# A change to a kernel

A Trainium2 kernel in Tile for eight cores. Each change is traced through the code before it is run; then its result is given, and at the end why.

## The inputs

From the reference program:

~~~python
D_MODEL = 1024
BATCH = 1
SEQ = 1024
DEPTH = 1
N_MIXERS = 2
MLSTM_HEADS = 4
MLSTM_DQK = D_MODEL // (2 * MLSTM_HEADS)
MLSTM_DV = D_MODEL // MLSTM_HEADS
MLSTM_QK = MLSTM_HEADS * MLSTM_DQK
MLSTM_V = MLSTM_HEADS * MLSTM_DV
MLSTM_IN = 2 * MLSTM_QK + 2 * MLSTM_V + 2 * MLSTM_HEADS
CHUNK = 64
SCONV_WIDTH = D_MODEL
CONV_K = 3
D_FF = 2816
EPS = 1e-6
kernel_name = "xlstm_shortconv_convffn_hybrid"
_drawn_inputs = setup_float32
def setup_float32(seed: int = 0) -> dict:
    key = jax.random.key(0)
    ks = jax.random.split(key, 24)
    f32 = jnp.float32
    def nrm(k, shape, scale):
        return jax.random.normal(k, shape, f32) * scale
    def gain(k, shape):
        return 1.0 + 0.02 * jax.random.normal(k, shape, f32)
    b_i = 0.1 * jax.random.normal(ks[3], (MLSTM_HEADS,), f32)
    b_f = 3.0 + 0.5 * jax.random.normal(ks[4], (MLSTM_HEADS,), f32)
    return {
        "x": jax.random.normal(ks[0], (BATCH, SEQ, D_MODEL), f32),
        "l0_norm_mix": gain(ks[1], (D_MODEL,)),
        "l0_mlstm_w_in": nrm(ks[2], (D_MODEL, MLSTM_IN), D_MODEL ** -0.5),
        "l0_mlstm_b_gates": jnp.concatenate([b_i, b_f]),
        "l0_mlstm_head_norm": gain(ks[5], (MLSTM_HEADS, MLSTM_DV)),
        "l0_mlstm_w_out": nrm(ks[6], (MLSTM_V, D_MODEL), MLSTM_V ** -0.5),
        "l0_norm_ffn": gain(ks[7], (D_MODEL,)),
        "l0_ffn_w_up": nrm(ks[8], (D_MODEL, 2 * D_FF), D_MODEL ** -0.5),
        "l0_ffn_conv_w": nrm(ks[9], (CONV_K, 2 * D_FF), CONV_K ** -0.5),
        "l0_ffn_conv_b": nrm(ks[10], (2 * D_FF,), 0.02),
        "l0_ffn_w_down": nrm(ks[11], (D_FF, D_MODEL), D_FF ** -0.5),
        "l1_norm_mix": gain(ks[12], (D_MODEL,)),
        "l1_sconv_w_in": nrm(ks[13], (D_MODEL, 3 * SCONV_WIDTH), D_MODEL ** -0.5),
        "l1_sconv_conv_w": nrm(ks[14], (CONV_K, SCONV_WIDTH), CONV_K ** -0.5),
        "l1_sconv_conv_b": nrm(ks[15], (SCONV_WIDTH,), 0.02),
        "l1_sconv_w_out": nrm(ks[16], (SCONV_WIDTH, D_MODEL), SCONV_WIDTH ** -0.5),
        "l1_norm_ffn": gain(ks[17], (D_MODEL,)),
        "l1_ffn_w_up": nrm(ks[18], (D_MODEL, 2 * D_FF), D_MODEL ** -0.5),
        "l1_ffn_conv_w": nrm(ks[19], (CONV_K, 2 * D_FF), CONV_K ** -0.5),
        "l1_ffn_conv_b": nrm(ks[20], (2 * D_FF,), 0.02),
        "l1_ffn_w_down": nrm(ks[21], (D_FF, D_MODEL), D_FF ** -0.5),
        "final_norm": gain(ks[22], (D_MODEL,)),
    }
def setup_float32(seed=0):
    import zlib
    import numpy as np
    out = dict(_drawn_inputs(seed))
    spreads = {}
    factors = {'l0_mlstm_head_norm': 5.104,
     'l0_norm_ffn': 4.199,
     'l0_ffn_conv_b': 4.31,
     'final_norm': 2.818}
    for name, (base, spread) in spreads.items():
        noise = np.random.default_rng([zlib.crc32(name.encode()), seed]).standard_normal(out[name].shape)
        drawn = base * np.exp(spread * noise) if base else spread * noise
        out[name] = __import__('jax').numpy.asarray(drawn.astype(out[name].dtype))
    for name, factor in factors.items():
        out[name] = (out[name] * factor).astype(out[name].dtype)
    return out
def setup_inputs():
    return {k: jnp.asarray(v).astype(jnp.bfloat16) for k, v in setup_float32(0).items()}
~~~

## The kernel

This version passes the check below.

~~~python
from concourse import mybir, bass
from concourse.libnrt import PhysicalAddress, get_dma_mask_from_physical, logical_to_physical_core_id
from concourse.masks import make_identity
BF = mybir.dt.bfloat16
F32 = mybir.dt.float32
ALU = mybir.AluOpType
ACT = mybir.ActivationFunctionType
EPS = 1e-6
FF = 2816
Q = FF // 4
def input_shard_spec():
    quarter = ("core_b", "hbm")
    return {"x": (None, "core_a", None), "l0_mlstm_head_norm": (quarter, None)}
def _arms(tc):
    for arm in tc.SwitchCoreId([mybir.EngineType.Pool], n=512):
        lg = arm.logical
        base = lg - lg % 8
        phys = [logical_to_physical_core_id(base + r, arm.node_id_4, trn_type="TRN2") for r in range(8)]
        yield lg % 8, phys
def _send(tc, cc, sem, plan):
    for r, phys in _arms(tc):
        todo = plan(r)
        taken = 0
        transfers = []
        for dst_rank, n_eng, pieces in todo:
            legal = get_dma_mask_from_physical(phys[r], phys[dst_rank]) & ~taken
            engines = [e for e in range(16) if legal >> e & 1][:n_eng]
            assert len(engines) == n_eng
            mask = sum(1 << e for e in engines)
            taken |= mask
            pa = PhysicalAddress.from_phys(phys[dst_rank])
            transfers.append(bass.RemoteDMATransfer(
                dma_engine_mask=mask,
                pieces=[([src], [bass.Dst(dst, rid=pa.rid, pnc=pa.pnc, write_sem=sem.sem)]) for src, dst in pieces],
            ))
        if transfers:
            cc.remote_dma_fused(transfers)
def kernel(tc, ins, outs):
    nc = tc.nc
    out = outs[0]
    x = ins["x"]
    w_in = ins["l0_mlstm_w_in"]
    w_up = ins["l0_ffn_w_up"]
    w_down = ins["l0_ffn_w_down"]
    V, S, G, T, Y = nc.vector, nc.scalar, nc.gpsimd, nc.tensor, nc.sync
    with (
        tc.sbuf_pool(name="const", bufs=1) as cp,
        tc.sbuf_pool(name="work", bufs=2) as wk,
        tc.psum_pool(name="ps", bufs=8) as pp,
    ):
        def ps(name="ps"):
            return pp.tile([128, 512], F32, name=name, tag="ps")
        xr = cp.tile([128, 4, 1024], BF, name="xr", tag="A1")
        nhalf = cp.tile([128, 4], F32, name="nhalf")
        V.memset(nhalf[:], -0.5)
        rq = cp.tile([128, 8], F32, name="rq")
        grw = cp.tile([8, 128], BF, name="grw")
        S.dma_start(out=grw[:], in_=ins["l0_norm_mix"].rearrange("(k p) -> k p", p=128))
        S.activation(rq[0:1, 0:1], nhalf[0:1, 0:1], ACT.Softplus)
        for a in range(4):
            Y.dma_start(out=xr[:, a, :], in_=x[0, a * 128:(a + 1) * 128, :])
        wv = w_in.rearrange("(k p) c -> p k c", p=128)
        wg = cp.tile([128, 8, 8], BF, name="wg")
        Y.dma_start(out=wg[:], in_=wv[:, :, 3072:3080])
        hq = nc.sync.partition_id() % 4
        pidv = nc.vector.partition_id()
        hv = pidv % 4
        def rsqrt(dst, src, n):
            V.tensor_scalar(out=dst, in0=src, scalar1=EPS, scalar2=None, op0=ALU.add)
            G.tensor_tensor(out=dst, in0=dst, in1=nhalf[0:n, 0:dst.shape[1]], op=ALU.pow)
        stR = cp.tile([128, 260], BF, name="stR")
        hsR = [cp.tile([128, 4, 2, 64], BF, name=f"hsR{j}") for j in range(2)]
        x2R = [cp.tile([128, 4, 8, 64], BF, name=f"x2R{j}") for j in range(2)]
        haR = cp.tile([128, 16], BF, name="haR")
        acR = [cp.tile([128, 22, 64 + 2 * j], BF, name=f"acR{j}") for j in range(2)]
        gaR = [cp.tile([128, 4, 1024], BF, name=f"gaR{j}") for j in range(2)]
        gaX = cp.tile([2, 1024], BF, name="gaX")
        shared = [gaX[:], stR[:], haR[:]] + [t[:] for t in hsR + x2R + acR + gaR]
        idb = cp.tile([128, 128], BF, name="idb")
        make_identity(nc, idb[:])
        idf = cp.tile([128, 128], F32, name="idf")
        make_identity(nc, idf[:])
        onesf = cp.tile([128, 128], F32, name="onesf")
        V.memset(onesf[:], 1.0)
        onesn = cp.tile([128, 128], BF, name="onesn")
        V.memset(onesn[:], 1.0 / 1024.0)
        zrow = cp.tile([128, 512], BF, name="zrow")
        V.memset(zrow[:], 0.0)
        triu = cp.tile([128, 128], F32, name="triu")
        G.affine_select(out=triu[:], in_=onesf[:], pattern=[[1, 128]], compare_op=ALU.is_ge, fill=0.0, base=0, channel_multiplier=-1)
        nflag = cp.tile([128, 8], F32, name="nflag")
        V.memset(nflag[:, 0:4], 0.0)
        V.memset(nflag[:, 4:8], 1.0)
        flag = cp.tile([128, 1], F32, name="flag")
        V.tensor_copy(flag[:], nflag[:, bass.ds(pidv, 1)])
        wkv = cp.tile([128, 8, 384], BF, name="wkv", tag="A3")
        for lo in (0, 4):
            k = slice(lo, lo + 4)
            Y.dma_start(out=wkv[:, k, 0:128], in_=wv[:, k, bass.ds(hq * 128 + 512, 128)])
            Y.dma_start(out=wkv[:, k, 128:384], in_=wv[:, k, bass.ds(hq * 256 + 1024, 256)])
        bgb = cp.tile([128, 8], BF, name="bgb")
        Y.dma_start(out=bgb[:], in_=ins["l0_mlstm_b_gates"][:].partition_broadcast(128))
        wq = cp.tile([128, 8, 128], BF, name="wq", tag="A6")
        Y.dma_start(out=wq[:], in_=wv[:, :, bass.ds(hq * 128, 128)])
        wo = cp.tile([128, 8, 256], BF, name="wo", tag="A5")
        for lo in (0, 4):
            k = slice(lo, lo + 4)
            Y.dma_start(out=wo[:, k, :], in_=wv[:, k, bass.ds(hq * 256 + 2048, 256)])
        hnb = cp.tile([128, 256], BF, name="hnb")
        Y.dma_start(out=hnb[:], in_=ins["l0_mlstm_head_norm"][0].partition_broadcast(128))
        xo = cp.tile([64, 2, 1024], BF, name="xo")
        for j in range(2):
            Y.dma_start(out=xo[:, j, :], in_=x[0, bass.ds(hq * 64 + j * 256, 64), :])
        wout = cp.tile([128, 8, 1024], BF, name="wout", tag="A7")
        for k in range(8):
            Y.dma_start(out=wout[:, k, :], in_=ins["l0_mlstm_w_out"][k * 128:(k + 1) * 128, :])
        grf = cp.tile([16, 128], BF, name="grf")
        Y.dma_start(out=grf[0:8, :], in_=ins["l0_norm_ffn"].rearrange("(k p) -> k p", p=128))
        Y.dma_start(out=grf[8:16, :], in_=ins["final_norm"].rearrange("(k p) -> k p", p=128))
        wup = cp.tile([128, 8, 2 * Q], BF, name="wup")
        uv = w_up.rearrange("(k p) c -> p k c", p=128)
        def load_up(lo, gate):
            V.tensor_copy(wup[0:1, lo:lo + 4, 0:769:768], gate.rearrange("p (k c) -> p k c", k=4))
            for k in range(lo, lo + 4):
                Y.dma_start(out=wup[:, k, 0:Q], in_=uv[:, k, bass.ds(hq * Q, Q)])
                Y.dma_start(out=wup[:, k, Q + 64:2 * Q], in_=uv[:, k, bass.ds(hq * Q + FF, 640)])
            if lo == 0:
                Y.dma_start(out=wup[:, :, Q:Q + 64], in_=uv[:, :, bass.ds(hq * Q + (FF + 640), 64)])
        cw = cp.tile([44, 128], BF, name="cw")
        cwd = ins["l0_ffn_conv_w"].rearrange("t (g c) -> t g c", g=2)
        cbd = ins["l0_ffn_conv_b"].rearrange("(g c) -> g c", g=2)
        for g in range(2):
            for t in range(4):
                src = cwd[t, g] if t < 3 else cbd[g]
                Y.dma_start(out=cw[t * 10 + g * 5:t * 10 + g * 5 + 5, :], in_=src[bass.ds(hq * Q, 640)].rearrange("(i c) -> i c", c=128))
            Y.dma_start(out=cw[40:43, g * 64:g * 64 + 64], in_=cwd[:, g, bass.ds(hq * Q + 640, 64)])
            Y.dma_start(out=cw[43:44, g * 64:g * 64 + 64], in_=cbd[g:g + 1, bass.ds(hq * Q + 640, 64)])
        wdn = cp.tile([128, 22, 1024], BF, name="wdn")
        def load_down(hs, gate):
            V.tensor_copy(wdn[0:1, hs[0] * 5:hs[-1] * 5 + 5, 0:1], gate[:, 0:5 * len(hs)].unsqueeze(2))
            for h in hs:
                for i in range(5):
                    Y.dma_start(out=wdn[:, h * 5 + i, :], in_=w_down[h * Q + i * 128:h * Q + i * 128 + 128, :])
                p0 = (h % 2) * 64
                Y.dma_start(out=wdn[p0:p0 + 64, 20 + h // 2, :], in_=w_down[h * Q + 640:h * Q + 704, :])
        with tc.collective(replica_groups=[list(range(8))], shared_outs=shared, sems=16) as cc, tc.manual_schedule():
            sems = list(cc.sems)
            def warm(n):
                wp = ps("wp")
                for _ in range(n):
                    T.matmul(wp[:], lhsT=zrow[:, 0:128], rhs=zrow[:], start=True, stop=True)
            warm(5)
            gps = pp.tile([128, 8], BF, name="gps", tag="ps")
            T.transpose(gps[:], grw[:], idb[0:8, 0:8])
            gcol = cp.tile([128, 24], F32, name="gcol")
            V.tensor_copy(gcol[:, 0:8], gps[:])
            hn5 = cp.tile([128, 256], BF, name="hn5")
            onec = cp.tile([128, 1], BF, name="onec")
            V.memset(onec[:], 1.0)
            st = cp.tile([128, 260], BF, name="st")
            V.memset(st[:, 257:258], 0.0)
            lf = cp.tile([128, 5], F32, name="lf")
            V.memset(lf[:, 4:5], 0.0)
            lfp = cp.tile([128, 5], F32, name="lfp")
            V.memset(lfp[:, 0:1], 0.0)
            ssq = cp.tile([128, 4], F32, name="ssq")
            xg = cp.tile([128, 8, 512], BF, name="xg", tag="A2")
            gz = pp.tile([128, 4, 8], F32, name="gz", tag="ps")
            def blk(a):
                return slice(a * 128, a * 128 + 128)
            def gate_proj(a):
                for k in range(8):
                    T.matmul(gz[:, a, :], lhsT=xg[:, k, blk(a)], rhs=wg[:, k, :], start=(k == 0), stop=(k == 7))
            vau = cp.tile([128, 4, 256], BF, name="vau")
            kr = cp.tile([128, 4, 128], BF, name="kr")
            pks = {}
            def kv(a, ks):
                if a not in pks:
                    pks[a] = ps("pk")
                for k in ks:
                    T.matmul(pks[a][:, 0:384], lhsT=xg[:, k, blk(a)], rhs=wkv[:, k, :], start=(k == 0), stop=(k == 7))
            def kr_ev(a):
                V.tensor_scalar(out=kr[:, a, :], in0=pks[a][:, 0:128], scalar1=r[:, a:a + 1], scalar2=None, op0=ALU.mult)
            def v_ev(a):
                S.activation(vau[:, a, :], pks[a][:, 128:384], ACT.Copy, scale=r[:, a:a + 1])
            for a in range(4):
                junk = wk.tile([128, 1024], BF, name="junk", tag="junk", bufs=1)
                S.activation(junk[:], xr[:, a, :], ACT.Square, scale=1.0 / 32.0, accum_out=ssq[:, a:a + 1])
                pt = pp.tile([128, 8, 128], BF, name="pt", tag="ps")
                pt3 = pt
                if a == 3:
                    pt3 = pp.tile([128, 8, 128], BF, name="pt", tag="ps")
                for k in range(8):
                    T.transpose((pt if k < 5 else pt3)[:, k, :], xr[:, a, k * 128:(k + 1) * 128], idb[:])
                nv = 8 if a < 3 else 5
                if a == 2:
                    r = cp.tile([128, 4], F32, name="r")
                    rsqrt(r[:, 0:3], ssq[:, 0:3], 128)
                if a == 3:
                    rsqrt(r[:, 3:4], ssq[:, 3:4], 128)
                V.tensor_tensor(out=xg[:, 0:nv, blk(a)], in0=pt[:, 0:nv], in1=gcol[:, 0:nv].unsqueeze(2).to_broadcast([128, nv, 128]), op=ALU.mult)
                for k in range(nv, 8):
                    S.activation(xg[:, k, blk(a)], pt3[:, k, :], ACT.Copy, scale=gcol[:, k:k + 1])
                if a > 1:
                    gate_proj(a - 2)
                    if a == 2:
                        warm(2)
            for g in gaR + [gaX]:
                G.memset(g[:], 0.0)
            kv(0, range(0, 4))
            gate_proj(2)
            kv(1, range(0, 4))
            gate_proj(3)
            kv(0, range(4, 8))
            full = range(8)
            bgf = cp.tile([128, 8], F32, name="bgf")
            V.tensor_copy(bgf[:], bgb[:])
            zb = cp.tile([128, 4, 8], F32, name="zb")
            V.tensor_tensor(out=zb[:], in0=gz[:], in1=r[:].unsqueeze(2).to_broadcast([128, 4, 8]), op=ALU.mult)
            z2 = cp.tile([128, 4, 2], F32, name="z2")
            V.tensor_tensor(
                out=z2[:].unsqueeze(3), in0=zb[:].rearrange("p a (g h) -> p a g h", g=2)[:, :, :, bass.ds(hv, 1)],
                in1=bgf[:].rearrange("p (g h) -> p g h", g=2)[:, :, bass.ds(hv, 1)].unsqueeze(1).to_broadcast([128, 4, 2, 1]), op=ALU.add)
            li = z2[:, :, 0:1]
            S.activation(lf[:, 0:4].unsqueeze(2), z2[:, :, 1:2], ACT.Softplus, scale=-1.0)
            S.activation(rq[0:1, 0:1], nhalf[0:1, 0:1], ACT.Exp)
            V.tensor_tensor_scan(out=lfp[:, 1:5], data0=zrow[:, 0:4], data1=lf[:, 0:4], initial=0.0, op0=ALU.add, op1=ALU.add)
            kv(1, range(4, 6))
            bps = ps("bps")
            T.matmul(bps[:, 0:5], lhsT=triu[:], rhs=lf[:], start=True, stop=False)
            T.matmul(bps[:, 0:5], lhsT=onesf[:], rhs=lfp[:], start=False, stop=True)
            kv(1, range(6, 8))
            nb = cp.tile([128, 5], F32, name="nb")
            V.tensor_copy(nb[:], bps[:, 0:5])
            gs = cp.tile([128, 4], F32, name="gs")
            V.tensor_tensor(out=gs[:].unsqueeze(2), in0=li, in1=nb[:, 0:4].unsqueeze(2), op=ALU.add)
            gbc = ps("gbc")
            for c in range(4):
                T.matmul(gbc[:, blk(c)], lhsT=gs[:, c:c + 1].to_broadcast([128, 128]), rhs=idf[:], start=True, stop=True)
            kv(2, full)
            kr_ev(0)
            v_ev(0)
            kr_ev(1)
            v_ev(1)
            mbc = cp.tile([128, 512], F32, name="mbc", tag="A4")
            V.tensor_tensor_scan(out=mbc[:], data0=zrow[:], data1=gbc[:], initial=-3.0e38, op0=ALU.add, op1=ALU.max)
            mx = cp.tile([128, 2], F32, name="mx")
            V.tensor_scalar(out=mx[:, 0:1], in0=mbc[:, 511:512], scalar1=0.0, scalar2=None, op0=ALU.max)
            V.tensor_scalar(out=mx[:, 1:2], in0=mx[:, 0:1], scalar1=-1.0, scalar2=None, op0=ALU.mult)
            v_ev(2)
            ws = cp.tile([128, 4], F32, name="ws")
            S.activation(ws[:], gs[:], ACT.Exp, bias=mx[:, 1:2])
            rws = cp.tile([128, 4], F32, name="rws")
            V.tensor_tensor(out=st[:, 258:260].bitcast(F32), in0=mx[:, 0:1], in1=nb[:, 4:5], op=ALU.subtract)
            V.tensor_tensor(out=rws[:], in0=r[:], in1=ws[:], op=ALU.mult)
            kw = cp.tile([128, 4, 128], BF, name="kw")
            def weigh(c):
                V.tensor_scalar(out=kw[:, c, :], in0=pks[c][:, 0:128], scalar1=rws[:, c:c + 1], scalar2=None, op0=ALU.mult)
            dms = {}
            def decay1(c):
                lo = max(256, c * 128)
                n = 512 - lo
                dm = cp.tile([128, n], BF, name=f"dm1{c}")
                S.activation(dm[:], mbc[:, lo:lo + n], ACT.Exp, bias=gs[:, c:c + 1], scale=-1.0)
                if c >= 2:
                    G.affine_select(out=dm[:, 0:128], in_=dm[:, 0:128], pattern=[[1, 128]], compare_op=ALU.is_ge, fill=0.0, base=0, channel_multiplier=-1)
                dms[1, c] = (dm, lo, n)
            def decay(j):
                t0 = j * 256
                for c in range(2 * j + 2):
                    lo = max(t0, c * 128)
                    n = t0 + 256 - lo
                    dm = cp.tile([128, n], BF, name=f"dm{j}{c}")
                    S.activation(dm[:], mbc[:, lo:lo + n], ACT.Exp, bias=gs[:, c:c + 1], scale=-1.0)
                    if c >= 2 * j:
                        G.affine_select(out=dm[:, 0:128], in_=dm[:, 0:128], pattern=[[1, 128]], compare_op=ALU.is_ge, fill=0.0, base=0, channel_multiplier=-1)
                    dms[j, c] = (dm, lo, n)
            kv(3, full)
            weigh(0)
            weigh(1)
            weigh(2)
            v_ev(3)
            weigh(3)
            kr_ev(2)
            kr_ev(3)
            qT = cp.tile([128, 512], BF, name="qT")
            pqs = {}
            def queries(v, ks=full):
                if v not in pqs:
                    pqs[v] = ps("pq")
                pq = pqs[v]
                h2 = slice(v * 256, v * 256 + 256)
                for k in ks:
                    T.matmul(pq[:, 0:256], lhsT=wq[:, k, :], rhs=xg[:, k, h2], start=(k == 0), stop=(k == 7))
            def q_ev(v, eng):
                eng(qT[:, v * 256:v * 256 + 256], pqs[v][:, 0:256])
            queries(0, range(0, 4))
            stp = ps("stp")
            for c in range(4):
                T.matmul(stp[:, 0:256], lhsT=kw[:, c, :], rhs=vau[:, c, :], start=(c == 0), stop=(c == 3))
            for c in range(4):
                T.matmul(stp[:, 256:257], lhsT=kw[:, c, :], rhs=onec[:], start=(c == 0), stop=(c == 3))
            queries(0, range(4, 8))
            S.copy(st[:, 0:257], stp[:, 0:257])
            _send(tc, cc, sems[0], lambda q: [((q + 4) % 8, 8, [(st[:], stR[:])])])
            kT = cp.tile([128, 512], BF, name="kT")
            pkt = pp.tile([128, 512], BF, name="pkt", tag="ps")
            for a in range(4):
                T.transpose(pkt[:, blk(a)], kr[:, a, :], idb[:])
            mcp = ps("mcp")
            mcol = cp.tile([128, 4], F32, name="mcol")
            for a in range(2):
                T.matmul(mcp[:, a:a + 1], lhsT=mbc[0:1, blk(a)], rhs=onesf[0:1, 0:1], start=True, stop=True)
            q_ev(0, V.tensor_copy)
            S.copy(kT[:], pkt[:])
            decay(0)
            load_up(0, st[0:1, 0:8])
            hsT = [cp.tile([128, 4, 2, 64], BF, name=f"hsT{j}") for j in range(2)]
            og = cp.tile([128, 4, 256], BF, name="og")
            pT = {}
            nqs = {}
            scs = []
            for j in range(2):
                scs.append(cp.tile([128, 16], F32, name=f"sc{j}"))
            sps = {}
            def scores(j):
                for c in range(2 * j + 2):
                    dm, lo, n = dms[j, c]
                    if c % 2 == 0:
                        sp2 = ps("sp")
                    sps[j, c] = sp2[:, (c % 2) * 256:(c % 2) * 256 + n]
                    T.matmul(sps[j, c], lhsT=kT[:, blk(c)], rhs=qT[:, lo:lo + n], start=True, stop=True)
            def scores_ev(j, c):
                dm, lo, n = dms[j, c]
                p = cp.tile([128, n], BF, name=f"pT{j}{c}")
                V.tensor_tensor(out=p[:], in0=sps[j, c], in1=dm[:], op=ALU.mult)
                pT[j, c] = (p, lo)
            ths = {}
            def ogate(a):
                po = ps("po")
                for k in range(8):
                    T.matmul(po[:, 0:256], lhsT=xg[:, k, blk(a)], rhs=wo[:, k, :], start=(k == 0), stop=(k == 7))
                def ev():
                    th = wk.tile([128, 256], BF, name="th", tag="th", bufs=4)
                    S.activation(th[:], po[:, 0:256], ACT.Tanh, scale=rq[:, 4 + a:5 + a])
                    ths[a] = th
                return ev
            def ogate_ev(a):
                V.scalar_tensor_tensor(out=og[:, a, :], in0=ths[a][:], scalar=1.0, in1=hn5[:], op0=ALU.add, op1=ALU.mult)
            dns = {}
            def nq_new(a):
                if a % 2 == 0:
                    dns[a // 2] = pp.tile([128, 4], F32, name="dn", tag="ps")
                nqs[a] = ps("nq")
            def intra(a):
                j, u = a // 2, a % 2
                if a not in nqs:
                    nq_new(a)
                for c in range(a + 1):
                    p, lo = pT[j, c]
                    T.matmul(nqs[a][:, 0:256], lhsT=p[:, a * 128 - lo:a * 128 - lo + 128], rhs=vau[:, c, :], start=(c == 0), stop=(c == a))
                for c in range(a + 1):
                    p, lo = pT[j, c]
                    T.matmul(dns[j][:, u:u + 1], lhsT=p[:, a * 128 - lo:a * 128 - lo + 128], rhs=onec[:], start=(c == 0), stop=(c == a))
            def inter(a):
                j, u = a // 2, a % 2
                if a not in nqs:
                    nq_new(a)
                T.matmul(nqs[a][:, 256:512], lhsT=qT[:, blk(a)], rhs=cin[:, 0:256], start=True, stop=True)
                T.matmul(dns[j][:, 2 + u:3 + u], lhsT=qT[:, blk(a)], rhs=cin[:, 256:257], start=True, stop=True)
            hh = {}
            tms = {}
            def mix_tm(a):
                tms[a] = wk.tile([128, 256], F32, name="tm", tag="tm")
                S.activation(tms[a][:], nqs[a][:, 256:512], ACT.Copy, scale=ab[:, 4 + a:5 + a])
            def mix_h(a):
                sc = scs[a // 2]
                u = a % 2
                hh[a] = wk.tile([128, 256], F32, name="hs", tag="hs", bufs=4)
                V.scalar_tensor_tensor(out=hh[a][:], in0=nqs[a][:, 0:256], scalar=ab[:, a:a + 1], in1=tms[a][:], op0=ALU.mult, op1=ALU.add)
                jk = wk.tile([128, 256], BF, name="jk", tag="jk")
                S.activation(jk[:], hh[a][:], ACT.Square, scale=1.0 / 16.0, accum_out=sc[:, 10 + u:11 + u])
            def mix_dn(j):
                sc = scs[j]
                al, be = ab[:, 2 * j:2 * j + 2], ab[:, 4 + 2 * j:6 + 2 * j]
                V.tensor_tensor(out=sc[:, 0:2], in0=dns[j][:, 0:2], in1=al, op=ALU.mult)
                V.tensor_tensor(out=sc[:, 2:4], in0=dns[j][:, 2:4], in1=be, op=ALU.mult)
                V.tensor_tensor(out=sc[:, 0:2], in0=sc[:, 0:2], in1=sc[:, 2:4], op=ALU.add)
            def mix_den(j):
                sc = scs[j]
                G.tensor_scalar(out=sc[:, 2:4], in0=sc[:, 0:2], scalar1=EPS, scalar2=None, op0=ALU.mult)
                G.tensor_tensor(out=sc[:, 4:6], in0=sc[:, 0:2], in1=sc[:, 2:4], op=ALU.mult)
            def mix_pow(j, u):
                sc = scs[j]
                a = 2 * j + u
                V.tensor_scalar(out=sc[:, 8 + u:9 + u], in0=sc[:, 4 + u:5 + u], scalar1=em2[:, a:a + 1], scalar2=sc[:, 10 + u:11 + u], op0=ALU.max, op1=ALU.add)
                G.tensor_tensor(out=sc[:, 14 + u:15 + u], in0=sc[:, 8 + u:9 + u], in1=nhalf[:, 0:1], op=ALU.pow)
            tps = {}
            hgs = {}
            def gated(j, u):
                sc = scs[j]
                hg = wk.tile([128, 256], BF, name="hg", tag="hg")
                V.scalar_tensor_tensor(out=hg[:], in0=hh[2 * j + u][:], scalar=sc[:, 14 + u:15 + u], in1=og[:, 2 * j + u, :], op0=ALU.mult, op1=ALU.mult)
                hgs[j, u] = hg
            def heads(j):
                for u in range(2):
                    tp = pp.tile([128, 2, 128], BF, name="tp", tag="ps")
                    for v in range(2):
                        T.transpose(tp[:, v, :], hgs[j, u][:, v * 128:(v + 1) * 128], idb[:])
                    src = tp[:].rearrange("p v (q t) -> p q v t", q=2)
                    if u == 0:
                        S.copy(hsT[j][:, 0:2], src)
                    else:
                        V.tensor_copy(hsT[j][:, 2:4], src)
                _send(tc, cc, sems[1 + j], lambda q, j=j: [
                    ((q // 4) * 4 + (q + i) % 4, 4, [(hsT[j][:, (q + i) % 4], hsR[j][:, q % 4])]) for i in range(4)])
            x2t = cp.tile([128, 1040], F32, name="x2t", tag="A3")
            x2 = [x2t[:, 0:512].rearrange("p (d t) -> p d t", d=8), x2t[:, 512:1040].rearrange("p (d t) -> p d t", d=8)]
            x2nt = cp.tile([128, 2, 8, 64], BF, name="x2nt", tag="A4")
            x2n = [x2nt[:, j] for j in range(2)]
            sqs, xgs, rps, r2s = {}, {}, {}, {}
            xbs = {}
            def out_proj(j, half):
                if half == 0:
                    cc.wait_inc(sems[1 + j], 16, acquire=[hsR[j][:]])
                    sqs[j] = wk.tile([128, 8, 64], BF, name="sq", tag="sq")
                    xgs[j] = wk.tile([128, 8, 64], F32, name="xgf", tag="xgf", bufs=1)
                d0, w = (0, 5) if half == 0 else (5, 3)
                xb = pp.tile([128, w, 64], F32, name="xb", tag="ps")
                xbs[j, half] = xb
                for d in range(w):
                    for k in range(8):
                        T.matmul(xb[:, d, :], lhsT=wout[:, k, (d0 + d) * 128:(d0 + d + 1) * 128], rhs=hsR[j][:, k // 2, k % 2, :], start=(k == 0), stop=(k == 7))
            def out_ev(j, half):
                d0, w = (0, 5) if half == 0 else (5, 3)
                dd = slice(d0, d0 + w)
                xb = xbs[j, half]
                V.tensor_tensor(out=x2[j][:, dd, 0:64], in0=xb[:], in1=xT[:, j, dd], op=ALU.add)
                S.activation(sqs[j][:, dd], x2[j][:, dd, 0:64], ACT.Square)
                G.tensor_tensor(out=xgs[j][:, dd], in0=x2[j][:, dd, 0:64], in1=gcol[:, 8 + d0:8 + d0 + w].unsqueeze(2).to_broadcast([128, w, 64]), op=ALU.mult)
            r2s = {}
            def ffn_norm1(j):
                rps[j] = ps("rp")
                for d in range(8):
                    T.matmul(rps[j][0:64, 0:1], lhsT=sqs[j][:, d, :], rhs=onesn[:, 0:1], start=(d == 0), stop=(d == 7))
                r2s[j] = wk.tile([64, 1], F32, name="r2", tag="r2")
                rsqrt(r2s[j][:], rps[j][0:64, 0:1], 64)
            def ffn_norm2(j):
                T.matmul(rps[j][:, 64:128], lhsT=r2s[j][:].to_broadcast([64, 128]), rhs=idf[0:64, 0:64], start=True, stop=True)
                V.tensor_tensor(out=x2n[j], in0=xgs[j][:], in1=rps[j][:, 64:128].unsqueeze(1).to_broadcast([128, 8, 64]), op=ALU.mult)
                if j == 1:
                    V.tensor_copy(hal[:], x2n[1][:, :, 62:64])
                    hal2 = hal[:].rearrange("p k t -> p (k t)")
                    _send(tc, cc, sems[5], lambda q: [
                        (4 - (q // 4) * 4 + i, 2, [(hal2, haR[:])]) for i in range(4)] if q % 4 == 3 else [])
                _send(tc, cc, sems[3 + j], lambda q: [
                    ((q // 4) * 4 + (q + i) % 4, 4, [(x2n[j], x2R[j][:, q % 4])]) for i in range(4)])
            xT = cp.tile([128, 2, 8, 64], BF, name="xT")
            def own_rows(j):
                xp = pp.tile([128, 8, 64], BF, name="xp", tag="ps")
                for k in range(8):
                    T.transpose(xp[:, k, :], xo[:, j, k * 128:(k + 1) * 128], idb[0:64, 0:64])
                return lambda: S.copy(xT[:, j], xp[:])
            scores(0)
            for a in range(2, 4):
                T.matmul(mcp[:, a:a + 1], lhsT=mbc[0:1, blk(a)], rhs=onesf[0:1, 0:1], start=True, stop=True)
            V.tensor_scalar(out=rq[:, 0:4], in0=r[:], scalar1=float(128 ** -0.5), scalar2=None, op0=ALU.mult)
            V.tensor_scalar(out=rq[:, 4:8], in0=r[:], scalar1=0.5, scalar2=None, op0=ALU.mult)
            V.tensor_scalar(out=hn5[:], in0=hnb[:], scalar1=0.5, scalar2=None, op0=ALU.mult)
            po0 = ogate(0)
            for c in range(4):
                decay1(c)
            scores_ev(0, 0)
            scores_ev(0, 1)
            V.tensor_copy(mcol[:], mcp[:, 0:4])
            intra(0)
            intra(1)
            cc.wait_inc(sems[0], 8, acquire=[stR[:]])
            cin = cp.tile([128, 257], BF, name="cin")
            m_in = cp.tile([128, 1], F32, name="m_in")
            mt = cp.tile([128, 4], F32, name="mt")
            ea = cp.tile([128, 12], F32, name="ea")
            V.tensor_tensor(out=m_in[:], in0=stR[:, 258:260].bitcast(F32), in1=flag[:], op=ALU.mult)
            V.tensor_scalar(out=mt[:], in0=mcol[:], scalar1=m_in[:], scalar2=None, op0=ALU.max)
            V.tensor_tensor(out=ea[:, 0:4], in0=mcol[:], in1=mt[:], op=ALU.subtract)
            V.tensor_scalar(out=ea[:, 4:8], in0=mt[:], scalar1=-1.0, scalar2=m_in[:], op0=ALU.mult, op1=ALU.add)
            V.scalar_tensor_tensor(out=ea[:, 8:12], in0=mt[:], scalar=-1.0, in1=nb[:, 0:4], op0=ALU.mult, op1=ALU.add)
            V.tensor_scalar(out=cin[:], in0=stR[:, 0:257], scalar1=flag[:], scalar2=None, op0=ALU.mult)
            S.activation(ea[:], ea[:], ACT.Exp)
            ab = cp.tile([128, 8], F32, name="ab")
            V.tensor_tensor(out=ab[:].rearrange("p (u c) -> p u c", u=2), in0=ea[:, 0:8].rearrange("p (u c) -> p u c", u=2), in1=rq[:, 0:4].unsqueeze(1).to_broadcast([128, 2, 4]), op=ALU.mult)
            em2 = cp.tile([128, 4], F32, name="em2")
            inter(0)
            inter(1)
            po0()
            mix_tm(0)
            mix_tm(1)
            po1 = ogate(1)
            queries(1)
            V.scalar_tensor_tensor(out=em2[:], in0=ea[:, 8:12], scalar=EPS, in1=ea[:, 8:12], op0=ALU.mult, op1=ALU.mult)
            mix_dn(0)
            mix_h(0)
            mix_h(1)
            mix_den(0)
            po1()
            q_ev(1, S.copy)
            mix_pow(0, 0)
            mix_pow(0, 1)
            ogate_ev(0)
            ogate_ev(1)
            inter(2)
            inter(3)
            scores(1)
            mix_tm(2)
            mix_tm(3)
            gated(0, 0)
            gated(0, 1)
            scores_ev(1, 0)
            heads(0)
            S.activation(rq[0:1, 0:1], nhalf[0:1, 0:1], ACT.Silu)
            load_up(4, hsT[0][0:1, 0, 0, 0:8])
            scores_ev(1, 1)
            scores_ev(1, 2)
            scores_ev(1, 3)
            intra(2)
            intra(3)
            xe0 = own_rows(0)
            xe0()
            mix_h(2)
            mix_h(3)
            mix_dn(1)
            mix_den(1)
            gps2 = pp.tile([128, 16], BF, name="gps2", tag="ps")
            T.transpose(gps2[:], grf[:], idb[0:16, 0:16])
            V.tensor_copy(gcol[:, 8:24], gps2[:])
            hal = cp.tile([128, 8, 2], BF, name="hal")
            out_proj(0, 0)
            out_ev(0, 0)
            out_proj(0, 1)
            out_ev(0, 1)
            ffn_norm1(0)
            mix_pow(1, 0)
            mix_pow(1, 1)
            po2 = ogate(2)
            po2()
            ffn_norm2(0)
            po3 = ogate(3)
            po3()
            xe1 = own_rows(1)
            ogate_ev(2)
            gated(1, 0)
            ogate_ev(3)
            gated(1, 1)
            xe1()
            heads(1)
            load_down([0, 1], hsT[1][0:1, 2, 0, 0:10])
            warm(4)
            cpp = pp.tile([128, 44], BF, name="cpp", tag="ps")
            T.transpose(cpp[:], cw[:], idb[0:44, 0:44])
            cwf = cp.tile([128, 4, 11], F32, name="cwf")
            V.tensor_copy(cwf[:, :, 0:10], cpp[:, 0:40].rearrange("p (t i) -> p t i", t=4))
            V.tensor_copy(cwf[:, :, 10:11], cpp[:, 40:44].unsqueeze(2))
            def wtile(k, i):
                c = i * 128 if i < 5 else 640 if i == 10 else 768 + (i - 5) * 128
                return wup[:, k, c:c + 128]
            pS = cp.tile([128, 11, 514], BF, name="pS", tag="A1")
            actb = cp.tile([128, 3120], BF, name="actb", tag="A2")
            act0 = actb[:, 0:1536].rearrange("p (q i t) -> p q i t", q=4, i=6)
            act1 = actb[:, 1536:3120].rearrange("p (q i t) -> p q i t", q=4, i=6)
            act = [act0, act1]
            G.memset(act1[:, 1:4, :, 64:66], 0.0)
            x2K = cp.tile([128, 8, 258], BF, name="x2K", tag="A7")
            us = {}
            def up(j, i):
                pu = ps("pu")
                n = 256 + 2 * j
                for k in range(8):
                    T.matmul(pu[:, 0:n], lhsT=wtile(k, i), rhs=x2K[:, k, :] if j else x2R[0][:, :, k, :], start=(k == 0), stop=(k == 7))
                S.copy(pS[:, i, j * 256:j * 256 + n], pu[:, 0:n])
                u = wk.tile([128, 256], BF, name="u", tag="u", bufs=12)
                S.activation(u[:], pu[:, 0:256], ACT.Identity, scale=cwf[:, 2, i:i + 1], bias=cwf[:, 3, i:i + 1])
                us[j, i] = u
            def glu(j, i):
                if i < 5:
                    gg, vv, lo = us[j, i][:], us[j, 5 + i][:], 0
                else:
                    gg, vv, lo = us[j, 10][0:64, :], us[j, 10][64:128, :], 64
                sg = wk.tile([128, 256], BF, name="sg", tag="sg", bufs=3)
                S.activation(sg[lo:128, :], gg, ACT.Silu)
                E = V if j == 1 and i == 4 else G
                E.tensor_tensor(out=act[j][lo:128, :, i, 0:64], in0=sg[lo:128, :].rearrange("p (q t) -> p q t", q=4), in1=vv.rearrange("p (q t) -> p q t", q=4), op=ALU.mult)
            def conv(j, i):
                u = us[j, i]
                lo = 2 - 2 * j
                o = j * 256 + lo - 2
                n = 256 - lo
                for t in (1, 0):
                    V.scalar_tensor_tensor(out=u[:, lo:256], in0=pS[:, i, o + t:o + t + n], scalar=cwf[:, t, i:i + 1], in1=u[:, lo:256], op0=ALU.mult, op1=ALU.add)
            hc = cp.tile([128, 11, 4], F32, name="hc")
            hd = cp.tile([128, 11, 2], F32, name="hd")
            hu = cp.tile([128, 11, 2], F32, name="hu")
            hs2 = cp.tile([128, 6, 2], F32, name="hsg")
            def tap(t):
                return cwf[:, t, :].unsqueeze(2).to_broadcast([128, 11, 2])
            def head_first():
                G.tensor_copy(hc[:, :, 2:4], pS[:, :, 0:2])
                G.tensor_tensor(out=hd[:], in0=hc[:, :, 2:4], in1=tap(2), op=ALU.mult)
                G.tensor_tensor(out=hd[:], in0=hd[:], in1=tap(3), op=ALU.add)
            def head_last():
                G.tensor_copy(hc[:, :, 0:2], pS[:, :, 512:514])
                for t in range(2):
                    G.tensor_tensor(out=hu[:], in0=hc[:, :, t:t + 2], in1=tap(t), op=ALU.mult)
                    G.tensor_tensor(out=hd[:], in0=hd[:], in1=hu[:], op=ALU.add)
                S.activation(hs2[:, 0:5, :], hd[:, 0:5, :], ACT.Silu)
                S.activation(hs2[64:128, 5, :], hd[0:64, 10, :], ACT.Silu)
                G.tensor_tensor(out=act1[:, 0, 0:5, 64:66], in0=hs2[:, 0:5, :], in1=hd[:, 5:10, :], op=ALU.mult)
                G.tensor_tensor(out=act1[64:128, 0, 5, 64:66], in0=hs2[64:128, 5, :], in1=hd[64:128, 10, :], op=ALU.mult)
            def exch(j):
                def plan(q):
                    h = q % 4
                    p0 = (h % 2) * 64
                    todo = []
                    for i in range(4):
                        d = (h + i) % 4
                        todo.append(((q // 4) * 4 + d, 4, [
                            (act[j][:, d, 0:5, :], acR[j][:, h * 5:h * 5 + 5, :]),
                            (act[j][64:128, d, 5, :], acR[j][p0:p0 + 64, 20 + h // 2, :]),
                        ]))
                    return todo
                _send(tc, cc, sems[6 + j], plan)
            cc.wait_inc(sems[3], 16, acquire=[x2R[0][:]])
            up(0, 0)
            up(0, 5)
            conv(0, 0)
            conv(0, 5)
            out_proj(1, 0)
            out_ev(1, 0)
            out_proj(1, 1)
            out_ev(1, 1)
            up(0, 1)
            ffn_norm1(1)
            up(0, 6)
            conv(0, 1)
            ffn_norm2(1)
            up(0, 2)
            up(0, 7)
            conv(0, 6)
            load_down([2, 3], hal[0:1, :, :].rearrange("p k t -> p (k t)"))
            glu(0, 0)
            tiles = [(0, [2, 7]), (0, [3, 8]), (0, [4, 9]), (0, [10]), (1, [10]), (1, [0, 5]), (1, [1, 6]), (1, [2, 7]), (1, [3, 8]), (1, [4, 9])]
            ready = (0, 1)
            for n, (j, ii) in enumerate(tiles):
                if n:
                    if n == 2:
                        cc.wait_inc(sems[5], 2, acquire=[haR[:]])
                        cc.wait_inc(sems[4], 16, acquire=[x2R[1][:]])
                        G.tensor_scalar(out=x2K[:, :, 256:258], in0=haR[:].rearrange("p (k t) -> p k t", t=2), scalar1=flag[:], scalar2=None, op0=ALU.mult)
                        for q in range(4):
                            (V if q else G).tensor_copy(x2K[:, :, q * 64:q * 64 + 64], x2R[1][:, q])
                    for i in ii:
                        up(j, i)
                if n == 9:
                    head_last()
                if ready:
                    glu(*ready)
                if n == 4:
                    head_first()
                if n == 5:
                    exch(0)
                for i in ii:
                    conv(j, i)
                ready = (j, min(ii[0], 5))
            G.tensor_copy(x2[1][:, :, 64:66], x2[0][:, :, 0:2])
            glu(*ready)
            exch(1)
            x3t = cp.tile([128, 1040], F32, name="x3t", tag="A5")
            x3 = [x3t[:, 0:512].rearrange("p (d t) -> p d t", d=8), x3t[:, 512:1040].rearrange("p (d t) -> p d t", d=8)]
            x3gt = cp.tile([128, 1040], BF, name="x3gt", tag="A6")
            x3g = [x3gt[:, 0:512].rearrange("p (d t) -> p d t", d=8), x3gt[:, 512:1040].rearrange("p (d t) -> p d t", d=8)]
            sq3 = [cp.tile([128, 8, 64 + 2 * j], BF, name=f"sq3{j}") for j in range(2)]
            def down(j, ds):
                yb = ps("yb")
                w = len(ds)
                m = 64 + 2 * j
                yv = yb[:, 0:w * m].rearrange("p (d t) -> p d t", d=w)
                for u, d in enumerate(ds):
                    for k in range(22):
                        T.matmul(yv[:, u, :], lhsT=wdn[:, k, d * 128:(d + 1) * 128], rhs=acR[j][:, k, :], start=(k == 0), stop=(k == 21))
                dd = slice(ds[0], ds[0] + w)
                V.tensor_tensor(out=x3[j][:, dd], in0=yv, in1=x2[j][:, dd], op=ALU.add)
                S.activation(sq3[j][:, dd], x3[j][:, dd], ACT.Square)
                V.tensor_tensor(out=x3g[j][:, dd], in0=x3[j][:, dd], in1=gcol[:, 16 + ds[0]:16 + ds[0] + w].unsqueeze(2).to_broadcast([128, w, m]), op=ALU.mult)
            def finish(j):
                m = 64 + 2 * j
                rp = ps("rp")
                for d in range(8):
                    T.matmul(rp[0:m, 0:1], lhsT=sq3[j][:, d, :], rhs=onesn[:, 0:1], start=(d == 0), stop=(d == 7))
                r3 = wk.tile([m, 1], F32, name="r3", tag="r3")
                rsqrt(r3[:], rp[0:m, 0:1], m)
                xts = [pp.tile([m, 512], BF, name="xt", tag="ps") for _ in range(2)]
                for d in range(8):
                    T.transpose(xts[d // 4][:, (d % 4) * 128:(d % 4) * 128 + 128], x3g[j][:, d, :], idb[:])
                fo = wk.tile([m, 1024], BF, name="fo", tag="fo", bufs=1)
                S.activation(fo[:, 0:512], xts[0][:], ACT.Copy, scale=r3[:])
                V.tensor_scalar(out=fo[:, 512:1024], in0=xts[1][:], scalar1=r3[:], scalar2=None, op0=ALU.mult)
                for q, phys in _arms(tc):
                    if q:
                        legal = get_dma_mask_from_physical(phys[q], phys[0])
                        engines = [e for e in range(16) if legal >> e & 1][:8]
                        mask = sum(1 << e for e in engines)
                        pa = PhysicalAddress.from_phys(phys[0])
                        p0 = (q // 4) * 64
                        pieces = [(fo[0:64], gaR[j][p0:p0 + 64, q % 4, :])]
                        if j == 1 and q == 4:
                            pieces.append((fo[64:66], gaX[:]))
                        cc.remote_dma_fused([bass.RemoteDMATransfer(dma_engine_mask=mask, pieces=[
                            ([src], [bass.Dst(dst, rid=pa.rid, pnc=pa.pnc, write_sem=sems[8 + 2 * j + q // 4].sem)]) for src, dst in pieces])])
                    else:
                        for half in range(2):
                            cc.wait_inc(sems[8 + 2 * j + half], 24 + 8 * half, acquire=[gaR[j][half * 64:half * 64 + 64]] + ([gaX[:]] if j and half else []))
                t0 = j * 256
                Y.dma_start(out=out[0, t0 + 2 - 2 * j:t0 + 64, :], in_=fo[2 - 2 * j:64])
                if j:
                    Y.dma_start(out=out[0, 0:2, :], in_=fo[64:66])
                Y.dma_start(out=out[0, t0 + 64:t0 + 256, :].rearrange("(q t) d -> t q d", q=3), in_=gaR[j][0:64, 1:4])
                t0 += 512
                if j:
                    for q in range(4):
                        (Y, S)[q % 2].dma_start(out=out[0, t0 + q * 64:t0 + q * 64 + 64, :], in_=gaR[j][64:128, q])
                    S.dma_start(out=out[0, 512:514, :], in_=gaX[:])
                else:
                    Y.dma_start(out=out[0, t0 + 2:t0 + 64, :], in_=gaR[j][66:128, 0])
                    Y.dma_start(out=out[0, t0 + 64:t0 + 256, :].rearrange("(q t) d -> t q d", q=3), in_=gaR[j][64:128, 1:4])
            cc.wait_inc(sems[6], 16, acquire=[acR[0][:]])
            down(0, [0, 1, 2, 3])
            down(0, [4, 5, 6, 7])
            cc.wait_inc(sems[7], 16, acquire=[acR[1][:]])
            down(1, [0])
            finish(0)
            down(1, [1, 2, 3])
            down(1, [4, 5, 6])
            down(1, [7])
            finish(1)
~~~

## The check

Each version is built for the chip and then run in the instruction-level simulator with its race detector on. The run must end, and the outputs must be finite and agree with the reference within bounds. A version can fail by a data race, a semaphore race, a deadlock, NaN or inf, wrong values, a read of memory that it has not written, or a refusal by the build. The simulator fills memory that was never written with NaN and refuses most reads of bytes that still belong to an earlier tile. Tile gives a tile its slot at its first write; tiles of one tag take their slots in the order in which the code first writes them, while other ready work may be reordered; a deadlock over slots is found when the kernel is built. The race detector takes semaphore waits and drains, with what follows from them, as order. Queue order serves between TensorE's matmuls and transposes, except in the row-tile case below; on another engine it does not order a compute instruction's write after an earlier compute instruction's read, whatever the distance. It also counts as data races, when nothing orders them, two engines on one PSUM bank and 32-partition quadrant, reads included; two matmuls from different row tiles of one tiling mode into one bank and quadrant; and two Pool instructions in which different Q7 cores both read or both write the same 16 partitions, the cores being counted from each operand's start partition. A wait on an engine's compute instruction covers its earlier compute instructions. Most reads of SBUF or PSUM bytes last written under another tensor's name are refused, padding included.

## Change 1, to the kernel above

~~~diff
--- before.py
+++ after.py
@@ -129,12 +129,13 @@
         cw = cp.tile([44, 128], BF, name="cw")
         cwd = ins["l0_ffn_conv_w"].rearrange("t (g c) -> t g c", g=2)
         cbd = ins["l0_ffn_conv_b"].rearrange("(g c) -> g c", g=2)
-        for g in range(2):
-            for t in range(4):
-                src = cwd[t, g] if t < 3 else cbd[g]
-                Y.dma_start(out=cw[t * 10 + g * 5:t * 10 + g * 5 + 5, :], in_=src[bass.ds(hq * Q, 640)].rearrange("(i c) -> i c", c=128))
-            Y.dma_start(out=cw[40:43, g * 64:g * 64 + 64], in_=cwd[:, g, bass.ds(hq * Q + 640, 64)])
-            Y.dma_start(out=cw[43:44, g * 64:g * 64 + 64], in_=cbd[g:g + 1, bass.ds(hq * Q + 640, 64)])
+        def load_conv():
+            for g in range(2):
+                Y.dma_start(out=cw[g * 20:g * 20 + 15, :], in_=cwd[:, g, bass.ds(hq * Q, 640)].rearrange("t (i c) -> t i c", c=128))
+                Y.dma_start(out=cw[g * 20 + 15:g * 20 + 20, :], in_=cbd[g, bass.ds(hq * Q, 640)].rearrange("(i c) -> i c", c=128))
+            for g in range(2):
+                Y.dma_start(out=cw[40:43, g * 64:g * 64 + 64], in_=cwd[:, g, bass.ds(hq * Q + 640, 64)])
+                Y.dma_start(out=cw[43:44, g * 64:g * 64 + 64], in_=cbd[g:g + 1, bass.ds(hq * Q + 640, 64)])
         wdn = cp.tile([128, 22, 1024], BF, name="wdn")
         def load_down(hs, gate):
             V.tensor_copy(wdn[0:1, hs[0] * 5:hs[-1] * 5 + 5, 0:1], gate[:, 0:5 * len(hs)].unsqueeze(2))
@@ -315,6 +316,7 @@
             S.copy(kT[:], pkt[:])
             decay(0)
             load_up(0, st[0:1, 0:8])
+            load_conv()
             hsT = [cp.tile([128, 4, 2, 64], BF, name=f"hsT{j}") for j in range(2)]
             og = cp.tile([128, 4, 256], BF, name="og")
             pT = {}
@@ -336,9 +338,12 @@
                 V.tensor_tensor(out=p[:], in0=sps[j, c], in1=dm[:], op=ALU.mult)
                 pT[j, c] = (p, lo)
             ths = {}
-            def ogate(a):
-                po = ps("po")
-                for k in range(8):
+            pos = {}
+            def ogate(a, ks=full):
+                if a not in pos:
+                    pos[a] = ps("po")
+                po = pos[a]
+                for k in ks:
                     T.matmul(po[:, 0:256], lhsT=xg[:, k, blk(a)], rhs=wo[:, k, :], start=(k == 0), stop=(k == 7))
                 def ev():
                     th = wk.tile([128, 256], BF, name="th", tag="th", bufs=4)
@@ -402,8 +407,10 @@
                 hg = wk.tile([128, 256], BF, name="hg", tag="hg")
                 V.scalar_tensor_tensor(out=hg[:], in0=hh[2 * j + u][:], scalar=sc[:, 14 + u:15 + u], in1=og[:, 2 * j + u, :], op0=ALU.mult, op1=ALU.mult)
                 hgs[j, u] = hg
-            def heads(j):
+            def heads(j, nw=0):
                 for u in range(2):
+                    if u:
+                        warm(nw)
                     tp = pp.tile([128, 2, 128], BF, name="tp", tag="ps")
                     for v in range(2):
                         T.transpose(tp[:, v, :], hgs[j, u][:, v * 128:(v + 1) * 128], idb[:])
@@ -506,6 +513,9 @@
             q_ev(1, S.copy)
             mix_pow(0, 0)
             mix_pow(0, 1)
+            gps2 = pp.tile([128, 16], BF, name="gps2", tag="ps")
+            T.transpose(gps2[:], grf[:], idb[0:16, 0:16])
+            S.copy(gcol[:, 8:24], gps2[:])
             ogate_ev(0)
             ogate_ev(1)
             inter(2)
@@ -530,9 +540,6 @@
             mix_h(3)
             mix_dn(1)
             mix_den(1)
-            gps2 = pp.tile([128, 16], BF, name="gps2", tag="ps")
-            T.transpose(gps2[:], grf[:], idb[0:16, 0:16])
-            V.tensor_copy(gcol[:, 8:24], gps2[:])
             hal = cp.tile([128, 8, 2], BF, name="hal")
             out_proj(0, 0)
             out_ev(0, 0)
@@ -541,25 +548,27 @@
             ffn_norm1(0)
             mix_pow(1, 0)
             mix_pow(1, 1)
-            po2 = ogate(2)
+            ogate(2, range(0, 5))
+            ffn_norm2(0)
+            po2 = ogate(2, range(5, 8))
             po2()
-            ffn_norm2(0)
             po3 = ogate(3)
             po3()
             xe1 = own_rows(1)
+            warm(2)
             ogate_ev(2)
+            cpp = pp.tile([128, 44], BF, name="cpp", tag="ps")
+            T.transpose(cpp[:], cw[:], idb[0:44, 0:44])
+            cwf = cp.tile([128, 4, 11], F32, name="cwf")
+            V.tensor_copy(cwf[:, :, 0:10].rearrange("p t (g i) -> p g t i", g=2), cpp[:, 0:40].rearrange("p (g t i) -> p g t i", g=2, t=4))
+            V.tensor_copy(cwf[:, :, 10:11], cpp[:, 40:44].unsqueeze(2))
             gated(1, 0)
             ogate_ev(3)
             gated(1, 1)
             xe1()
-            heads(1)
+            heads(1, 2)
             load_down([0, 1], hsT[1][0:1, 2, 0, 0:10])
-            warm(4)
-            cpp = pp.tile([128, 44], BF, name="cpp", tag="ps")
-            T.transpose(cpp[:], cw[:], idb[0:44, 0:44])
-            cwf = cp.tile([128, 4, 11], F32, name="cwf")
-            V.tensor_copy(cwf[:, :, 0:10], cpp[:, 0:40].rearrange("p (t i) -> p t i", t=4))
-            V.tensor_copy(cwf[:, :, 10:11], cpp[:, 40:44].unsqueeze(2))
+            warm(2)
             def wtile(k, i):
                 c = i * 128 if i < 5 else 640 if i == 10 else 768 + (i - 5) * 128
                 return wup[:, k, c:c + 128]
@@ -725,9 +734,8 @@
                 Y.dma_start(out=out[0, t0 + 64:t0 + 256, :].rearrange("(q t) d -> t q d", q=3), in_=gaR[j][0:64, 1:4])
                 t0 += 512
                 if j:
-                    for q in range(4):
-                        (Y, S)[q % 2].dma_start(out=out[0, t0 + q * 64:t0 + q * 64 + 64, :], in_=gaR[j][64:128, q])
-                    S.dma_start(out=out[0, 512:514, :], in_=gaX[:])
+                    Y.dma_start(out=out[0, t0:t0 + 256, :].rearrange("(q t) d -> t q d", q=4), in_=gaR[j][64:128])
+                    Y.dma_start(out=out[0, 512:514, :], in_=gaX[:])
                 else:
                     Y.dma_start(out=out[0, t0 + 2:t0 + 64, :], in_=gaR[j][66:128, 0])
                     Y.dma_start(out=out[0, t0 + 64:t0 + 256, :].rearrange("(q t) d -> t q d", q=3), in_=gaR[j][64:128, 1:4])
~~~

### Trace

**Step 1. The hunks.**
- Conv loads: `cw` (44 rows) is filled by a function `load_conv()`. Rows become g-major, and three tap loads per `g` merge into one.
- `load_conv()` is called after `load_up(0, ...)`, on the sync queue.
- `ogate(a, ks=full)` keeps its PSUM tile in `pos`.
- `heads(j, nw=0)` calls `warm(nw)` before the second transpose pair.
- `gps2` moves up to after `mix_pow(0, 1)`, and its evacuation moves from V to S. The old site is removed.
- `ogate(2)` is split 5 + 3 around `ffn_norm2(0)`, and a `warm(2)` is added.
- `cpp`/`cwf` move before `gated(1, 0)`, with a new view in the copy. `heads(1, 2)`, and the later `warm(4)` becomes `warm(2)`.
- `finish(1)`: four row stores become one on Y, and the `gaX` store moves from S to Y.

**Step 2. Are all 44 rows of `cw` written, with the right data?** For g=0, `cw[0:15]` takes taps and `cw[15:20]` takes bias. For g=1 these are `cw[20:35]` and `cw[35:40]`. Rows 40:43 and 43 are filled in column halves g*64, so both halves of each are covered.
The source `cwd[:, g, ds(hq*Q, 640)]` is [3, 640]; viewed "t (i c) -> t i c" it is [3, 5, 128]. In order, element (t, i, c) goes to row g*20 + 5t + i. First: (0,0) to row 0. Middle: g=0, (1,2) to row 7. Last: g=1, (2,4) to row 34. No row is missing for `T.transpose(cpp[:], cw[:], ...)`.

**Step 3. Is the merged load a legal DMA?** The destination is [15, 128] and the source [3, 5, 128]; both hold 1920 elements, but the shapes differ. Merging t and i on the source is impossible, because t steps 2*FF and i steps 128.
The Trainium skill's DMA page takes the engine count k from each side's own slowest dimension (here 15 and 3, giving k = 3) and reports DMAs whose two sides' dims are split differently, so the hardware does not need equal shapes. The SBUF side steps partitions in dim 0 only, which meets that page's addressing rule. Whether the builder compares shapes or element counts is not in the printed lines. This remains a doubt, not a finding.

**Step 4. Does the `cwf` copy undo the new layout?** The output view "p t (g i) -> p g t i" of `cwf[:, :, 0:10]` is [128, 2, 4, 5] with steps 5, 11, 1. The input "p (g t i) -> p g t i" of `cpp[:, 0:40]` is [128, 2, 4, 5] with steps 20, 5, 1.
So `cwf[:, t, 5g+i]` = `cpp[:, 20g+5t+i]`. For (g,t,i) = (1,3,2) column 37 is row 35+2, bias group 1, tile 2, going to `cwf[:, 3, 7]`, as `up(j, 7)` reads it. Column 10 of each t still comes from 40:44. Three free dims, PSUM read in bf16 and SBUF write in fp32 are legal on V. Values agree with the old layout.

**Step 5. Can the later `load_conv` stall the sync queue in a circle?** `load_up(0)` DMAs wait on a V copy from `st`, which is written before the first send. `load_conv` DMAs follow and need nothing else. Next on Y come `load_up(4)`, gated on `hsT[0]`, then `load_down`, gated on `hsT[1]`.
The `cw` transpose on TensorE waits on these DMAs. The DMAs wait only on `st` and on V work before `scores(0)`, so nothing upstream needs `cpp`. `hq` is the sync engine's own value. No cycle.

**Step 6. `gps2` earlier: operands, writers, order.** `grf` is loaded on Y before any gated load, all 16 rows. `gps2` is bf16 [128, 16], written whole by the transpose. S reads PSUM and writes `gcol[:, 8:24]` in SBUF, which is legal.
Columns 0:8 were written by V and are disjoint. The first readers of 8:24 are the G product in `out_ev(0, 0)`, later in the text, for which the tracked dependency supplies the wait. The neighbour before it on S is `q_ev(1, S.copy)`; after it on TensorE is `inter(2)`, which needs nothing from `gps2`. Closed by `S.copy(gcol[:, 8:24], gps2[:])` preceding `out_proj(0, 0)`.

**Step 7. PSUM slots: is there ever a ninth live tile of tag "ps"?** Before `gps2`: `mix_dn(0)` ends dn0, `mix_h(0)` and `mix_h(1)` end nq0 and nq1, `po1()` and `q_ev(1)` end po1 and pq1. So `gps2` is alone.
Then dn1, nq2, nq3, two `sp` tiles: 5, and `heads(0)` adds at most two: 7. At the split: rp(0) and po2, with the xb tiles already read by `out_ev`: 2. `po3` makes at most 3.
Around `cpp`: xp (read later by `xe1()`), wp, cpp: 3. In `heads(1, 2)`: tp, wp, tp, with xp. All stay under 8, and each tile's readers precede what follows. No slot deadlock.

**Step 8. What does `warm(0)` do in `heads(0)`?** `ps("wp")` creates a tile, and `range(0)` emits no matmul. A tile takes its slot at its first write, so this one never takes a slot or gates another. A complaint about an unaccessed tile cannot be ruled out from the printed lines, but no line reads it.

**Step 9. Does the split `ogate(2)` keep its sum?** The first call issues k=0..4 with `start=(k == 0)`, the second k=5..7 with `stop` at 7, into the same `pos[2]`. Between them `ffn_norm2(0)` issues a `start=True` matmul into `rps[0]`, another tile and so another bank. The PSUM page says a start flag clears bits only in its own 2 KiB bank, so the partial sum survives.
`full` is defined before `def ogate`. The discarded first closure emits nothing. `ogate_ev(2)` reads `ths[2]`, set by `po2()`. `xg` (A2) and `wo` (A5) are still read before `actb` and `x3t` reuse those tags.

**Step 10. `ffn_norm2(0)` earlier than the tail of `ogate(2)`.** It needs `r2s[0]` and `xgs[0]`, both made in `ffn_norm1(0)` and `out_ev`. `x2nt` reuses A4; the last `mbc` readers, `decay1` and the `mcp` matmuls, came long before. Its Pool send follows the two `mix_pow(1, u)` powers, as before. No wait was dropped.

**Step 11. Final stores.** For j=1, t0 = 256 + 512 = 768. `out[0, 768:1024]` viewed "(q t) d -> t q d", q=4, is [64, 4, 1024], as is `gaR[1][64:128]`: (t, q) goes to row 768 + 64q + t, the old mapping.
`gaX` goes to rows 512:514, while the j=0 store begins at 514. No rows overlap, so one queue or two makes no race. The data's readiness still rests on `cc.wait_inc(... acquire=[gaR[j][half * 64:...]] + ([gaX[:]] ...))`, which covers both halves and `gaX`.

**Step 12. Weighing.** Row maps, accumulation groups, slots and queue order all close. The doubts left are builder checks: unequal shapes in the merged tap load, and the tile `warm(0)` never touches. The riskiest new access is the `cw[g * 20:g * 20 + 15, :]` load. Its numbers are closed by the `cwf` copy with "p (g t i) -> p g t i". The expectation is that the version passes; a build refusal is the next likeliest outcome.

Verdict before the run: it passes the check (chance of passing: 80 in 100).

### Result

The version passed the check.

## Why change 1 passed

A near version read memory that it had not written, or went out of bounds:

~~~text
concourse.bass_interp.WorkerFailure: Worker process crashed during simulation: 1 (exit code 1), 2 (exit code 1), 3 (exit code 1), 4 (exit code 1), 5 (exit code 1), 6 (exit code 1), 7 (exit code 1), 8 (exit code 1)
Worker 1 raised ValueError: cw_184: access pattern [[1280, 3], [1, 640]] at element offset 0, with 2-byte elements, spans bytes [0, 1280) of each partition, counted from the tensor's first byte there, but the tensor's bytes there are [0, 256). On trn2 a run past the end does not wrap into the next partition: it lands on whatever is allocated after the tensor in the same one. Keep the access inside the tensor, or allocate one tensor that covers the whole range
[cut]
~~~

From that version to this one:

~~~diff
--- before.py
+++ after.py
@@ -132,8 +132,6 @@
         def load_conv():
             for g in range(2):
-                Y.dma_start(
-                    out=cw[0:30, :].rearrange("(t r) c -> t r c", r=10)[:, g * 5:g * 5 + 5, :],
-                    in_=cwd[:, g, bass.ds(hq * Q, 640)].rearrange("t (i c) -> t i c", c=128))
-                Y.dma_start(out=cw[30 + g * 5:35 + g * 5, :], in_=cbd[g, bass.ds(hq * Q, 640)].rearrange("(i c) -> i c", c=128))
+                Y.dma_start(out=cw[g * 20:g * 20 + 15, :], in_=cwd[:, g, bass.ds(hq * Q, 640)].rearrange("t (i c) -> t i c", c=128))
+                Y.dma_start(out=cw[g * 20 + 15:g * 20 + 20, :], in_=cbd[g, bass.ds(hq * Q, 640)].rearrange("(i c) -> i c", c=128))
             for g in range(2):
                 Y.dma_start(out=cw[40:43, g * 64:g * 64 + 64], in_=cwd[:, g, bass.ds(hq * Q + 640, 64)])
@@ -563,5 +561,5 @@
             T.transpose(cpp[:], cw[:], idb[0:44, 0:44])
             cwf = cp.tile([128, 4, 11], F32, name="cwf")
-            V.tensor_copy(cwf[:, :, 0:10], cpp[:, 0:40].rearrange("p (t i) -> p t i", t=4))
+            V.tensor_copy(cwf[:, :, 0:10].rearrange("p t (g i) -> p g t i", g=2), cpp[:, 0:40].rearrange("p (g t i) -> p g t i", g=2, t=4))
             V.tensor_copy(cwf[:, :, 10:11], cpp[:, 40:44].unsqueeze(2))
             gated(1, 0)
~~~

The risky place is the merged tap load, which must reach 15 rows of `cw` in one DMA. The rule, from the message and from the Trainium skill's DMA and SBUF pages, is that an SBUF operand takes its partitions from dim 0 alone; a later step of a whole row runs on inside the same partition.

The near version wrote `cw[0:30, :].rearrange("(t r) c -> t r c", r=10)[:, g * 5:g * 5 + 5, :]`. There t leads with a step of 10 rows, 10 * 128 = 1280 elements, and the 5 rows behind it fold into one run of 5 * 128 = 640 elements. That is the message's `[[1280, 3], [1, 640]]`: 1280 bytes in a partition where `cw` has 256, so the run was refused. By the message, on trn2 such bytes land on whatever is allocated after the tensor in the same partition (not run).

This version stacks each group's 3 * 5 = 15 rows together, so `cw[g * 20:g * 20 + 15, :]` steps one row in dim 0 and then runs over that row's 128 elements, 256 bytes. The new order is undone in the `cwf` copy: "p (g t i) -> p g t i" steps only inside a partition, and `cwf[:, t, 5g+i]` receives column 20g + 5t + i.

The trace in hindsight. Steps 2 to 4 decided it: the row map, the SBUF side that "steps partitions in dim 0 only", and the copy that restores the tap order. Recounted, rows 7 and 34 and column 37 hold.

In step 3, "so the hardware does not need equal shapes" is only an inference: the differently split DMAs that the page reports are DRAM to DRAM, not loads into SBUF. Step 3 left open whether the builder accepts [15, 128] against [3, 5, 128], and step 8 whether it objects to the tile that `warm(0)` never touches; both rested on unseen builder behaviour, and the passing run settles both for the build and the simulator.

To carry over. When several DMAs into SBUF are merged into one, write out the SBUF side's access pattern: only dim 0 may step partitions, and the rest must stay within one row's bytes. If rows are regrouped to achieve that, check that every reader's view undoes the new order.
